# A change to a kernel

A Trainium2 kernel in Tile. Each change is traced through the code before it is run; then its result is given, and at the end why.

## The inputs

From the reference program:

~~~python
D_MODEL = 2048
BATCH = 1
SEQ = 512
DEPTH = 1
N_META = 16
CHUNK = 64
BLOCK = 128
PAD = BLOCK - N_META
CONV_W = 4
EPS = 1e-6
NEG = -1e30
DN_HEADS = 6
DN_DK = 128
DN_DV = 128
GLA_HEADS = 5
GLA_DK = 64
GLA_DV = 128
GLA_RANK = 16
GLA_NORMALIZER = 16.0
FOX_HEADS = 5
FOX_D = 128
DN_W = DN_HEADS * DN_DV
DN_KW = DN_HEADS * DN_DK
GLA_KW = GLA_HEADS * GLA_DK
GLA_W = GLA_HEADS * GLA_DV
FOX_W = FOX_HEADS * FOX_D
MIX_W = DN_W + GLA_W + FOX_W
DN_CONV_CH = 2 * DN_KW + DN_W
COL_SIZES = (DN_KW, DN_KW, DN_W, DN_W, DN_HEADS, DN_HEADS,
             GLA_KW, GLA_KW, GLA_W, GLA_W, GLA_RANK,
             FOX_W, FOX_W, FOX_W, FOX_W, FOX_HEADS)
IN_COLS = sum(COL_SIZES)
kernel_name = 'hymba_style_deltanet_gla_fox_hybrid'
_drawn_inputs = setup_inputs
def setup_inputs(seed: int = 0) -> dict:
    key = jax.random.key(seed)
    ks = jax.random.split(key, 16)
    f32 = jnp.float32
    x = jax.random.normal(ks[0], (BATCH, SEQ, D_MODEL), f32)
    meta_tokens = jax.random.normal(ks[1], (N_META, D_MODEL), f32)
    norm_w = 1.0 + 0.02 * jax.random.normal(ks[2], (DEPTH, D_MODEL), f32)
    w_in = jax.random.normal(ks[3], (DEPTH, D_MODEL, IN_COLS), f32) * D_MODEL ** -0.5
    conv_w = jax.random.normal(ks[4], (DEPTH, CONV_W, DN_CONV_CH), f32) * CONV_W ** -0.5
    a_log = jnp.log(jax.random.uniform(ks[5], (DEPTH, DN_HEADS), f32, 1.0, 16.0))
    dt = jnp.exp(jax.random.uniform(ks[6], (DEPTH, DN_HEADS), f32, math.log(1e-3), math.log(1e-1)))
    dt_bias = dt + jnp.log(-jnp.expm1(-dt))
    dn_norm_w = 1.0 + 0.02 * jax.random.normal(ks[7], (DEPTH, DN_DV), f32)
    w_gk2 = jax.random.normal(ks[8], (DEPTH, GLA_RANK, GLA_KW), f32) * GLA_RANK ** -0.5
    b_gk = 0.1 * jax.random.normal(ks[9], (DEPTH, GLA_KW), f32)
    gla_norm_w = 1.0 + 0.02 * jax.random.normal(ks[10], (DEPTH, GLA_DV), f32)
    b_f = 2.0 + 0.5 * jax.random.normal(ks[11], (DEPTH, FOX_HEADS), f32)
    w_out = jax.random.normal(ks[12], (DEPTH, MIX_W, D_MODEL), f32) * (MIX_W ** -0.5) * (2 * DEPTH) ** -0.5
    final_norm_w = 1.0 + 0.02 * jax.random.normal(ks[13], (D_MODEL,), f32)
    return {'x': x, 'meta_tokens': meta_tokens, 'norm_w': norm_w, 'w_in': w_in, 'conv_w': conv_w,
            'a_log': a_log, 'dt_bias': dt_bias, 'dn_norm_w': dn_norm_w, 'w_gk2': w_gk2,
            'b_gk': b_gk, 'gla_norm_w': gla_norm_w, 'b_f': b_f, 'w_out': w_out,
            'final_norm_w': final_norm_w}
def setup_inputs(seed=0):
    import zlib
    import numpy as np
    out = dict(_drawn_inputs(seed))
    spreads = {}
    factors = {'norm_w': 4.449,
     'a_log': 4.117,
     'dn_norm_w': 8.0,
     'b_gk': 5.891,
     'gla_norm_w': 8.0,
     'b_f': 4.113,
     'final_norm_w': 2.774}
    for name, (base, spread) in spreads.items():
        noise = np.random.default_rng([zlib.crc32(name.encode()), seed]).standard_normal(out[name].shape)
        drawn = base * np.exp(spread * noise) if base else spread * noise
        out[name] = jnp.asarray(drawn.astype(out[name].dtype))
    for name, factor in factors.items():
        out[name] = (out[name] * factor).astype(out[name].dtype)
    return out
~~~

## The kernel

This version passes the check below. Parts that the changes do not touch are left out, as marked.

~~~python
from contextlib import ExitStack
import concourse.bass as bass
import concourse.tile as tile
from concourse import mybir
from concourse._compat import with_exitstack
from concourse.masks import make_identity
F32 = mybir.dt.float32
F32R = mybir.dt.float32r
I32 = mybir.dt.int32
U8 = mybir.dt.uint8
BF16 = mybir.dt.bfloat16
AF = mybir.ActivationFunctionType
# ... lines 13 to 15 left out
P = 128
D = 2048
KT = D // P
NM = 16
S = 512
T = NM + S
HT = T // 2
NB = S // P
EPS = 1e-6
H = 3
NN = NB * H
BIG = 1e30
LOW = -87.0
DN_HEADS, GLA_HEADS, FOX_HEADS = 6, 5, 5
R0 = 32
R1 = R0 + 17
def _cols():
# ... lines 33 to 37 left out
    def add(key, cols):
# ... lines 39 to 63 left out
def tile_hybrid_trunk(ctx, tc, xT, xtok, mtok, w_gate, w_in, w_out, consts, lmask, fin_w, out, dbg=None):
    nc = tc.nc
    ctx.enter_context(nc.allow_low_precision("operands are split exactly into two parts"))
# ... lines 67 to 89 stand in the diff
        if name in dbg:
            nc.sync.dma_start(out=dbg[name], in_=ap)
    ident = cst.tile([P, P], F32, name="ident")
# ... lines 93 to 95 left out
    eps_c = cst.tile([P, 1], F32, name="eps_c")
# ... lines 97 to 100 left out
    nwc, cwc = cpk[:, 0:16], cpk[:, 16:88].rearrange("p (b w) -> p b w", w=4)
# ... lines 102 to 108 left out
    dnws = cst.tile([P, 1], F32, name="dnws")
# ... lines 110 to 115 left out
    def load_half(src, name):
        raw = wp.tile([P, 1024], F32, tag="raw", name=f"raw{name}")
        nc.sync.dma_start(out=raw, in_=src)
        hi = wp.tile([P, 1024], F32R, tag="hi", name=f"whi{name}")
        lo = wp.tile([P, 1024], F32R, tag="lo", name=f"wlo{name}")
        split(raw, hi, lo)
        return hi, lo
    def split(raw, hi, lo):
        with tc.high_priority(offset=1000000):
# ... lines 125 to 131 stand in the diff
        for j in range(n):
            k = k0 + j
            for wt, xx in ((hi, xh), (hi, xl), (lo, xh)):
# ... lines 135 to 169 left out
    def x_sums(q):
        a, b = xs[q], xs[q + 4]
        L, R = slice(0, HT), slice(HT, T)
# ... lines 173 to 193 left out
        raw, hi, lo = (t[:, i % 2] for t in fw_[i // 2])
# ... lines 195 to 227 left out
    V.tensor_tensor(out=rsc, in0=ssq[:, :, 0], in1=ssq[:, :, 1], op=ALU.add)
    A.activation(rsc, rsc, AF.Ln, scale=1.0 / D, bias=eps_c)
    A.activation(rsc, rsc, AF.Exp, scale=-0.5)
# ... lines 231 to 246 left out
        V.tensor_tensor(out=w3[:, :, 64:], in0=r3, in1=w3[:, :, 0:64].bitcast(F32), op=ALU.subtract)
        wg.append(w3)
    def evac(parts, dst, off=0, rows=slice(0, P), scale=None):
        for p_, t0, n in parts:
# ... lines 251 to 256 left out
    def silu(dst, src, name, alloc=None):
        n = src.shape[-1]
        t = (row if alloc is None else alloc)(f"st{name}")[:, :n]
        G.tensor_scalar_max(t, src, LOW)
        A.activation(t, t, AF.Exp, scale=-1.0)
        A.activation(t, t, AF.Ln, bias=1.0)
# ... lines 263 to 268 stand in the diff
        z = (row if alloc is None else alloc)(f"z{kind}{h}")[:, :T]
        V.tensor_tensor(out=z[:, :S], in0=p_, in1=rstd[:, t0 : t0 + n], op=ALU.mult)
        if t is None:
            t = zrow(f"zs{kind}{h}")[:, :S]
# ... lines 273 to 279 stand in the diff
        for xx in (xh, xl):
            for a in range(2):
                PE.matmul(pgate[a][:, :HT], wg[k // 8][:, k % 8, :], xx[k][:, a * HT : (a + 1) * HT],
                          start=(k == 0 and xx is xh), stop=(k == KT - 1 and xx is xl))
    for a in range(2):
        h_ = slice(a * HT, (a + 1) * HT)
        g2 = zrow(f"g2{a}", (64, HT))
        A.copy(g2, pgate[a][64:, :HT])
# ... lines 288 to 294 stand in the diff
    spill = {}
    xpart = lambda k0, s: tuple((lambda j, t=t: t[k0 + j][:, s]) for t in (xh, xl))
    tpart = lambda d, s: tuple((lambda j, w=w: d[j // 2][w][:, j % 2, s]) for w in range(2))
    L, R = slice(0, HT), slice(HT, T)
    RHS = {1: xpart(0, L), 2: xpart(8, L), 3: xpart(8, R), 4: tpart(tb_, L), 5: tpart(ta, L), 6: tpart(tb_, R),
           7: tpart(ta, R)}
    def operand(src, name):
        hi = wp.tile([P, 1024], F32R, tag="hi", name=f"whi{name}")
        lo = wp.tile([P, 1024], F32R, tag="lo", name=f"wlo{name}")
        A.copy(hi, src)
        V.tensor_tensor(out=lo, in0=src, in1=hi.bitcast(F32), op=ALU.subtract)
        return hi, lo
    def product(n, ps, w, first):
        hi, lo = w
# ... lines 309 to 316 left out
    class Pair:
# ... lines 318 to 322 left out
            t = wp.tile([P, 1024], F32, tag="raw", name=f"pr{self.i}{blk}{half}") if raw else \
# ... lines 324 to 326 left out
        def p1(self):
            i = self.i
# ... lines 329 to 335 stand in the diff
            a12, a21, a22 = self.load(0, 1, True), self.load(1, 0, False), self.load(1, 1, False)
            y, z = self.bank(f"py{i}"), self.bank(f"pz{i}")
# ... lines 338 to 361 left out
    pairs = [Pair(i) for i in range(len(PAIRS))] + [None]
    pairs[0].p1()
# ... lines 364 to 371 stand in the diff
    gw = six.tile([P, 3, T], F32, tag="six", name="gw")
# ... lines 373 to 378 stand in the diff
        V.tensor_scalar(gt[gr], misc[gr], mcc[gr, 0:1], mcc[gr, 1:2], ALU.add, ALU.mult)
        V.scalar_tensor_tensor(out=ga[gr], in0=gt[gr], scalar=-1.0, in1=gt[gr], op0=ALU.mult, op1=ALU.min)
        A.activation(ga[gr], ga[gr], AF.Exp)
        A.activation(ga[gr], ga[gr], AF.Ln, bias=1.0)
        V.scalar_tensor_tensor(out=gt[gr], in0=gt[gr], scalar=0.0, in1=ga[gr], op0=ALU.min, op1=ALU.subtract)
# ... lines 384 to 387 left out
        pt = psm.tile([P, 512], F32, tag="m", name="ptg")
        for b in range(NB):
            PE.transpose(pt[:, b * 17 : b * 17 + 17], ga[gr, NM + b * P : NM + (b + 1) * P], ident[gr, gr])
# ... lines 391 to 396 stand in the diff
        t0 = 0 if meta else NM
        pb = row(f"pb{blk}")
        if meta:
# ... lines 400 to 406 stand in the diff
        silu(dst[:, t0:], c, f"c{blk}")
    def bsl(b):
        return slice(NM + b * P, NM + (b + 1) * P)
    def dn_keys(g):
        st = {}
        hs = range(H * g, H * g + H)
        kT = six.tile([P, H, T], F32, tag="six", name=f"kT{g}")
        for j, h in enumerate(hs):
            conv_silu(("dk", h), 6 + h, kT[:, j])
# ... lines 416 to 430 stand in the diff
            ts = slice(0, NM) if b == 4 else bsl(b)
            pk = psm.tile([P, 512], F32, tag="m", name=f"pk{g}{b}")
            for j in range(H):
                PE.transpose(pk[:r, j * P : (j + 1) * P], kT[:, j, ts], ident)
# ... lines 435 to 454 stand in the diff
            V.tensor_tensor(out=c(nb2), in0=c(tmp), in1=c(br), op=ALU.mult)
            V.scalar_tensor_tensor(out=c(tmp), in0=c(nb2), scalar=-1.0, in1=c(br), op0=ALU.mult, op1=ALU.mult)
            V.tensor_copy(c(br), c(nb2))
# ... lines 458 to 460 left out
        for b in (4, 0, 1, 2, 3):
            r = NM if b == 4 else P
            ts = slice(0, NM) if b == 4 else bsl(b)
            pg = psm.tile([P, 512], F32, tag="m", name=f"pg{g}{b}")
# ... lines 465 to 554 stand in the diff
        br = st["br"]
        for j in range(H):
            h = H * g + j
            v = row(f"v{h}")[:, :T]
            conv_silu(("dv", h), 12 + h, v)
            pv = psm.tile([P, 512], F32, tag="m", name=f"pv{h}")
# ... lines 561 to 579 stand in the diff
        ym = t15(f"ym{g}")
        A.copy(ym[:NM], py[:NM, : H * P].rearrange("p (h d) -> p h d", h=H))
# ... lines 582 to 657 stand in the diff
        pv = psm.tile([P, 512], F32, tag="m", name=f"pv{name}")
        for b in range(NB):
            PE.transpose(pv[:, b * P : (b + 1) * P], v[:, bsl(b)], ident)
# ... lines 661 to 664 left out
    kts, qts, ats = [], [], []
    def gla_pair(p):
        R = P if p < 2 else 64
        ne = 2 if p < 2 else 1
        qk = six.tile([P, 3, T], F32, tag="six", name=f"gqk{p}")
        kT, qT, gc = qk[:R, 0], qk[:R, 1], qk[:R, 2]
# ... lines 671 to 677 left out
        vt = six.tile([P, 2, S], F32, tag="six", name=f"gvt{p}")
# ... lines 679 to 688 left out
        V.scalar_tensor_tensor(out=t, in0=u, scalar=-1.0, in1=u, op0=ALU.mult, op1=ALU.min)
        A.activation(t, t, AF.Exp)
        A.activation(t, t, AF.Ln, bias=1.0)
        V.scalar_tensor_tensor(out=u, in0=u, scalar=0.0, in1=t, op0=ALU.min, op1=ALU.subtract)
# ... lines 693 to 698 left out
        at = ats[0]
# ... lines 700 to 707 left out
            d = wk.tile([P, S], F32, tag="gd", name=f"gdd{p}{li}")[:R]
# ... lines 709 to 749 left out
        V.tensor_tensor(out=d4, in0=g4[:, :, P - 1 : P].to_broadcast([R, NB, P]), in1=g4, op=ALU.subtract)
        A.activation(dd, dd, AF.Exp, scale=SC)
        G.tensor_tensor(out=d4, in0=d4, in1=k4, op=ALU.mult)
        kdt = row(f"kdt{p}")[:, :S].rearrange("p (b d) -> p b d", b=NB)
        pk = psm.tile([P, 512], F32, tag="m", name=f"pkd{p}")
# ... lines 755 to 758 left out
        V.tensor_tensor(out=dm, in0=gc[:, NM - 1 : NM].to_broadcast([R, NM]), in1=gc[:, :NM], op=ALU.subtract)
        A.activation(dm, dm, AF.Exp, scale=SC)
        V.tensor_tensor(out=dm, in0=dm, in1=kT[:, :NM], op=ALU.mult)
        pm = psm.tile([P, 512], F32, tag="m", name=f"pgm{p}")
# ... lines 763 to 767 left out
        G.tensor_tensor(out=qd, in0=qd, in1=qT[:, NM:], op=ALU.mult)
        eg = wk.tile([P, NB], F32, tag="geg", name=f"geg{p}")[:R]
        A.activation(eg, g4[:, :, P - 1], AF.Exp, scale=SC)
        p0 = psm.tile([P, 512], F32, tag="m", name=f"pg0{p}")
# ... lines 772 to 774 left out
        sst = wk.tile([P, P], F32, tag="gst", bufs=5, name=f"gs0{p}")[:R]
        A.copy(sst, p0[:R, :P])
        ss = [sst]
# ... lines 778 to 786 left out
        po = [psm.tile([P, 512], F32, tag="m", name=f"pgo{p}{e}") for e in range(ne)]
# ... lines 788 to 801 left out
                sq = wk.tile([P, P], BF16, tag="sq", name=f"gsq{p}{b}{e}")
# ... lines 803 to 815 left out
    def fox_head(h):
        qk = six.tile([P, 3, T], F32, tag="six", name=f"fqk{h}")
        kT, qT = qk[:, 0], qk[:, 2]
# ... lines 819 to 821 left out
        pv = psm.tile([P, 512], F32, tag="m", name=f"pvf{h}")
# ... lines 823 to 827 left out
        V.tensor_tensor(out=vlo, in0=pv, in1=vhi.bitcast(F32), op=ALU.subtract)
# ... lines 829 to 835 left out
        V.tensor_tensor(out=vm[:, 1], in0=pw[:, :P], in1=vm[:, 0].bitcast(F32), op=ALU.subtract)
        fetch(("fq", h), qT[:, NM:])
        cc = six.tile([P, 2 * T + S], F32, tag="six", name=f"fc{h}")
        z = wk.tile([P, S], F32, tag="gd", name=f"fz{h}") if h < 2 else cc[:, T + S : T + 2 * S]
# ... lines 840 to 843 left out
        G.affine_select(out=cm, in_=cb[:, NM:].rearrange("p (b t) -> p b t", b=NB), pattern=[[0, NB], [-1, P]],
                        base=0, channel_multiplier=1, compare_op=ALU.is_ge, fill=BIG)
# ... lines 846 to 850 left out
        hi, lo = (six.tile([P, 3, T], F32R, tag="six", name=f"fp{n}{h}") for n in ("hi", "lo"))
        p3 = t15(f"fp3{h}", (P, P))
        for b in range(NB):
            m = NM + b * P
            ts = bsl(b)
            pa = psm.tile([P, 512], F32, tag="m", name=f"pfa{h}{b}")
# ... lines 857 to 885 left out
        po = psm.tile([P, 512], F32, tag="m", name=f"pfo{h}")
        for jb in range(3):
            js, qs = slice(jb * P, (jb + 1) * P), slice(jb * P, S)
            for i, (v_, p_) in enumerate(((vhi, hi), (vhi, lo), (vlo, hi))):
                PE.matmul(po[:, qs], v_[:, js], p_[:, jb, qs], start=(jb + i == 0), stop=False)
        PE.matmul(po[:, 3 * P :], v3, p3, start=False, stop=False)
# ... lines 892 to 903 stand in the diff
    def late_q(kind, h, scale):
        t = zrow(f"q{kind}{h}")[:, :S]
        for p_, t0, n in inproj((kind, h), meta=False):
# ... lines 907 to 910 left out
    for h in range(GLA_HEADS):
        late_z("gz", h)
# ... lines 913 to 932 stand in the diff
        oh, ol = oparts[i]
        for n, (o_, w_) in enumerate(((oh, hi), (oh, lo), (ol, hi))):
            PE.matmul(p_, o_[:, s], w_, start=(first and n == 0), stop=(last and n == 2), **kw)
    LAST = 10
    halves = lambda w: [[t[:, j * 512 : (j + 1) * 512] for t in w] for j in range(2)]
    acc, wl = {}, {}
    def load_last(kp):
        raw = wp.tile([P, 1024], F32, tag="raw", name=f"rawl{kp}")
        nc.sync.dma_start(out=raw, in_=w_out[3, kp])
        wl[kp] = []
        for j in range(2):
            hi, lo = part(f"wlh{kp}{j}"), part(f"wll{kp}{j}")
            split(raw[:, j * 512 : (j + 1) * 512], hi, lo)
            wl[kp].append((hi, lo))
    def add(tb, cc, p_, c=slice(0, 512)):
        a = acc[tb, cc][:, c]
        V.tensor_tensor(out=a, in0=a, in1=p_[:, c], op=ALU.add)
    ss = wk.tile([P, 4, 5], F32, tag="fss", bufs=1, name="fss")
    rr = wk.tile([P, 4], F32, tag="frs", bufs=1, name="frs")
    def square(tb, cc, c=slice(0, 512), n=0):
        sq = row(f"sqf{tb}{cc}{n}")
        A.activation(sq[:, c], acc[tb, cc][:, c], AF.Square, accum_out=ss[:, tb, cc + n : cc + n + 1])
    def weigh(tb, cc):
        G.tensor_tensor(out=acc[tb, cc], in0=acc[tb, cc], in1=fw[cc], op=ALU.mult)
    def run(po_, cc, kp, first, last):
# ... lines 958 to 961 left out
    def sums(cc, k0, k1):
        pc = [psb.tile([P, 512], F32, tag="b", name=f"pa{cc}{k0}{tb}") for tb in range(4)]
        for kp in range(k0, k1):
# ... lines 965 to 980 stand in the diff
        split_o(i)
    for cc in range(4):
        sums(cc, 3, 5)
# ... lines 984 to 987 left out
    for cc in range(3):
        sums(cc, 5, 8)
        for tb in range(4):
# ... lines 991 to 997 stand in the diff
        for tb in range(4):
            weigh(tb, cc)
    pc = [psb.tile([P, 512], F32, tag="b", name=f"pz{tb}") for tb in range(4)]
    for tb in range(4):
        cuts = 2 if tb == 3 else 1
        for n in range(cuts):
            c = slice(512 // cuts * n, 512 // cuts * (n + 1))
            p_ = psm.tile([P, 512], F32, tag="m", name="pz") if n else pc[tb]
            for i in range(LAST, KT):
                hi, lo = wl[i // 2][i % 2]
# ... lines 1008 to 1012 left out
        A.activation(r, r, AF.Ln, scale=1.0 / D, bias=eps_c)
        A.activation(r, r, AF.Exp, scale=-0.5)
        for cc in (0, 1, 2, 3):
# ... lines 1016 to 1071 left out
~~~

## The check

Each version is built for the chip and then run in the instruction-level simulator with its race detector on. The run must end, and the outputs must be finite and agree with the reference within bounds. A version can fail by a data race, a semaphore race, a deadlock, NaN or inf, wrong values, a read of memory that it has not written, or a refusal by the build. The simulator fills memory that was never written with NaN and refuses most reads of bytes that still belong to an earlier tile. Tile gives a tile its slot at its first write; tiles of one tag take their slots in the order in which the code first writes them, while other ready work may be reordered; a deadlock over slots is found when the kernel is built.

## Change 1, to the kernel above

~~~diff
--- before.py
+++ after.py
@@ -67,23 +67,24 @@
     dbg = dbg or {}
     pool = lambda n, b, **kw: ctx.enter_context(tc.tile_pool(name=n, bufs=b, **kw))
     cst = pool("cst", 1)
-    hp = pool("hp", 2 * KT)
     wp = pool("wp", 2)
-    zp = pool("zp", 11)
+    zp = pool("zp", 5)
+    xpool = ExitStack()
+    hp = xpool.enter_context(tc.tile_pool(name="hp", bufs=2 * KT, side="right"))
     psb = pool("psb", 4, space=PSUM)
     psm = pool("psm", 4, space=PSUM)
     drp = pool("drp", 1, space=DRAM)
     early = ExitStack()
     tp = early.enter_context(tc.tile_pool(name="tp", bufs=16))
-    pa = early.enter_context(tc.tile_pool(name="pa", bufs=5))
+    pa = early.enter_context(tc.tile_pool(name="pa", bufs=8))
     def zrow(name, shape=(P, T), dt=F32):
         return zp.tile(list(shape), dt, tag="zs", name=name)
     def wide(name, shape=(P, 2, T), dt=F32):
         return pa.tile(list(shape), dt, tag="pa", name=name)
     def row(name, dt=F32):
-        return wk.tile([P, 3 + T], dt, tag="row", bufs=7, name=name)
+        return wk.tile([P, 3 + T], dt, tag="row", bufs=nrow, name=name)
     def t15(name, shape=(P, H, P), dt=F32):
-        return wk.tile(list(shape), dt, tag="t15", bufs=6, name=name)
+        return wk.tile(list(shape), dt, tag="t15", bufs=n15, name=name)
     V, A, G, PE = nc.vector, nc.scalar, nc.gpsimd, nc.tensor
     A.preload_act_table_set("natural_log_exp_and_others")
     def dump(name, ap):
@@ -125,7 +126,7 @@
             A.copy(hi, raw)
             V.tensor_tensor(out=lo, in0=raw, in1=hi.bitcast(F32), op=ALU.subtract)
     def part(name, n=512):
-        return hp.tile([P, T], F32R, tag="x", name=name)[:, :n]
+        return hp.tile([P, n], F32R, tag="x", name=name)
     xh, xl = {}, {}
     rstd = cst.tile([P, T], F32, name="rstd")
     def inproj_part(ps, parts, k0, n, hi, lo, m=P):
@@ -263,6 +264,10 @@
         A.activation(t, t, AF.Exp, scale=-1.0)
         V.tensor_tensor(out=dst, in0=src, in1=t, op=ALU.mult)
     zs = {}
+    dzs = [drp.tile([H, P, S], F32, name=f"dzs{g}") for g in range(2)]
+    def dn_gate(h):
+        gate_z("dz", h, alloc=zrow)
+        nc.gpsimd.dma_start(out=dzs[h // H][h % H], in_=zs["dz", h])
     def gate_z(kind, h, t=None, alloc=None):
         parts = inproj((kind, h), meta=False)
         p_, t0, n = parts[0]
@@ -273,7 +278,7 @@
         silu(t, z[:, :S], f"{kind}{h}", alloc)
         zs[kind, h] = t
     for h in range(NF):
-        gate_z("dz", h, alloc=zrow)
+        dn_gate(h)
     misc = cst.tile([64, T], F32, name="misc")
     pgate = [psb.tile([P, 512], F32, tag="b", name=f"pgate{a}") for a in range(2)]
     for k in range(KT):
@@ -288,7 +293,7 @@
         V.tensor_tensor(out=g2, in0=pgate[a][:64, :HT], in1=g2, op=ALU.add)
         V.tensor_tensor(out=misc[:, h_], in0=g2, in1=rstd[:64, h_], op=ALU.mult)
     for h in range(NF, DN_HEADS):
-        gate_z("dz", h, alloc=zrow)
+        dn_gate(h)
     PAIRS = [((w, h), (w, h + 1)) for w in ("dk", "dv", "dq") for h in range(0, DN_HEADS, 2)] \
         + [(("gk", 0), ("gk", 1)), (("gv", 0), ("gv", 1)), (("gv", 2), ("gv", 3)), (("gv", 4), ("gk", 2))] \
         + [(("fk", h), ("fv", h)) for h in range(FOX_HEADS)]
@@ -329,7 +334,8 @@
             self.a11 = self.load(0, 0, True)
             self.x = self.bank(f"px{i}")
             product(1, self.x, operand(self.a11, f"p{i}1"), True)
-            self.u = [zrow(f"u{i}{n}") for n in range(2)]
+            u = wide(f"u{i}")
+            self.u = [u[:, n] for n in range(2)]
             A.copy(self.u[0][:, L], self.x[:, :HT])
         def rest(self, follow):
             i, x, u, a11 = self.i, self.x, self.u, self.a11
@@ -364,8 +370,10 @@
     for i in range(len(PAIRS)):
         pairs[i].rest(pairs[i + 1])
     early.close()
-    six = ctx.enter_context(tc.tile_pool(name="six", bufs=8, reuse_waits="tile"))
-    wk = ctx.enter_context(tc.tile_pool(name="wk", bufs=2, reuse_waits="tile"))
+    mid = ExitStack()
+    six = mid.enter_context(tc.tile_pool(name="six", bufs=10, reuse_waits="tile"))
+    wk = mid.enter_context(tc.tile_pool(name="wk", bufs=2, reuse_waits="tile"))
+    nrow, n15 = 5, 12
     def fetch(key, dst, rows=slice(0, P)):
         nc.sync.dma_start(out=dst, in_=spill[key][rows])
     gr = slice(R0, R1)
@@ -373,6 +381,8 @@
     scm, gt, ga = gw[:, 0], gw[:, 1], gw[:, 2]
     gd = drp.tile([17, T], F32, name="gd")
     gcol = cst.tile([P, 5, 17], F32, name="gcol")
+    ngcol = cst.tile([P, 5, 17], F32, name="ngcol")
+    G.memset(gcol, 0.0)
     def gates():
         esc = cst.tile([P, 1], F32, name="esc")
         A.activation(esc[gr], mcc[gr, 2:3], AF.Exp)
@@ -391,6 +401,7 @@
         PE.transpose(pt[:NM, 4 * 17 : 5 * 17], ga[gr, 0:NM], ident[gr, gr])
         V.tensor_copy(gcol[:, 0:4, :], pt[:, : 4 * 17].rearrange("p (b r) -> p b r", b=4))
         V.tensor_copy(gcol[:NM, 4, :], pt[:NM, 4 * 17 : 5 * 17])
+        V.tensor_scalar_mul(ngcol, gcol, -1.0)
     gates()
     dump("gcol", gcol[:, 0:4])
     def conv_silu(key, blk, dst, meta=True):
@@ -400,7 +411,7 @@
             G.memset(pb[:, 0:3], 0.0)
         fetch(key, pb[:, 3:])
         c = row(f"cv{blk}")[:, t0:T]
-        V.tensor_scalar_mul(c, pb[:, t0:T], cwc[:, blk, 0:1])
+        A.activation(c, pb[:, t0:T], AF.Copy, scale=cwc[:, blk, 0:1])
         for w in range(1, 4):
             V.scalar_tensor_tensor(out=c, in0=pb[:, t0 + w : w + T], scalar=cwc[:, blk, w : w + 1], in1=c,
                                    op0=ALU.mult, op1=ALU.add)
@@ -416,15 +427,22 @@
         gb = six.tile([P, H, T], F32, tag="six", name=f"gb{g}")
         nc.scalar.dma_start(out=gb, in_=gd[6 + H * g : 6 + H * g + H, :].partition_broadcast(P))
         kd = six.tile([P, NN, P], F32, tag="six", name=f"kd{g}")
-        at = six.tile([P, NN, P], F32, tag="six", name=f"at{g}")
         an = six.tile([P, NN, P], F32, tag="six", name=f"an{g}")
         sk = wk.tile([P, 5, H], F32, tag="sk", name=f"sk{g}")
         kdm = t15(f"kdm{g}", (NM, H, P))
-        anm = wk.tile([NM, H, NM], F32, tag="anm", bufs=1, name=f"anm{g}")
-        atm = wk.tile([NM, H, NM], F32, tag="atm", bufs=1, name=f"atm{g}")
+        anm = wk.tile([NM, H, NM], F32, tag="anm", name=f"anm{g}")
         cols = wk.tile([P, 4, 5, H], F32, tag="cols", name=f"cols{g}")
         nb2, br, nbg, tmp = (cols[:, i] for i in range(4))
-        gcl = lambda b, j: gcol[:NM if b == 4 else P, b, 6 + H * g + j : 6 + H * g + j + 1]
+        lb = gcol[:, :, H * g : H * g + H]
+        gg = gcol[:, :, 6 + H * g : 6 + H * g + H]
+        ng = lambda b, j: ngcol[:NM if b == 4 else P, b, 6 + H * g + j : 6 + H * g + j + 1]
+        dl = wk.tile([P, 5, H], F32, tag="dl", name=f"dl{g}")
+        G.memset(dl, 0.0)
+        last = gb[:, :, NM - 1 :: P].rearrange("p h i -> p i h")
+        V.tensor_tensor(out=dl[:, 0:4], in0=last[:, 1:5], in1=gg[:, 0:4], op=ALU.subtract)
+        V.tensor_tensor(out=dl[:NM, 4:5], in0=last[:NM, 0:1], in1=gg[:NM, 4:5], op=ALU.subtract)
+        V.tensor_scalar_min(dl, dl, 0.0)
+        A.activation(dl, dl, AF.Exp)
         G.memset(sk, 1.0)
         for b in (4, 0, 1, 2, 3):
             r = NM if b == 4 else P
@@ -435,20 +453,11 @@
             for j in range(H):
                 sq = wk.tile([P, P], BF16, tag="sq", name=f"sqk{g}{b}{j}")
                 A.activation(sq[:r], pk[:r, j * P : (j + 1) * P], AF.Square, accum_out=sk[:r, b, j : j + 1])
-            e = at[:, b * H : b * H + H, :] if b < 4 else atm
-            for j in range(H):
-                V.tensor_scalar(e[:r, j, :], gb[:r, j, ts], gcl(b, j), 0.0, ALU.subtract, ALU.min)
-            A.activation(e, e, AF.Exp)
             for j in range(H):
                 dst = kd[:, b * H + j, :] if b < 4 else kdm[:, j, :]
-                V.tensor_scalar_mul(dst, pk[:r, j * P : (j + 1) * P], e[:r, j, r - 1 : r])
-            if b < 4:
-                G.affine_select(out=e, in_=e, pattern=[[0, H], [1, P]], base=0, channel_multiplier=-1,
-                                compare_op=ALU.is_ge, fill=0.0)
+                A.activation(dst, pk[:r, j * P : (j + 1) * P], AF.Copy, scale=dl[:r, b, j : j + 1])
         A.activation(tmp, sk, AF.Ln, bias=eps_c)
         A.activation(br, tmp, AF.Exp, scale=-0.5)
-        lb = gcol[:, :, H * g : H * g + H]
-        gg = gcol[:, :, 6 + H * g : 6 + H * g + H]
         for sl, r in ((slice(0, 4), P), (slice(4, 5), NM)):
             c = lambda t: t[:r, sl, :]
             A.activation(c(tmp), c(lb), AF.Exp)
@@ -465,90 +474,91 @@
             e2 = t15(f"e2{g}{b}")
             for j in range(H):
                 PE.matmul(pg[:r, j * r : (j + 1) * r], kT[:, j, ts], kT[:, j, ts], start=True, stop=True)
-                V.tensor_scalar(e2[:r, j, :r], gb[:r, j, ts], gcl(b, j), 0.0, ALU.subtract, ALU.max)
+                A.activation(e2[:r, j, :r], gb[:r, j, ts], AF.Relu, bias=ng(b, j))
             A.activation(e2[:r, :, :r], e2[:r, :, :r], AF.Exp, scale=-1.0)
+            G.affine_select(out=e2[:r, :, :r], in_=e2[:r, :, :r], pattern=[[0, H], [-1, r]], base=0,
+                            channel_multiplier=1, compare_op=ALU.is_gt, fill=0.0)
             for j in range(H):
                 dst = an[:, b * H + j, :] if b < 4 else anm[:, j, :]
                 V.scalar_tensor_tensor(out=dst, in0=pg[:r, j * r : (j + 1) * r], scalar=nb2[:r, b, j : j + 1],
                                        in1=e2[:r, j, :r], op0=ALU.mult, op1=ALU.mult)
-        st.update(kT=kT, kd=kd, at=at, an=an, kdm=kdm, anm=anm, br=br, nbg=nbg)
+        st.update(kT=kT, kd=kd, an=an, kdm=kdm, anm=anm, br=br, nbg=nbg)
         return st
-    def dn_inverse(g, st):
-        an, anm = st["an"], st["anm"]
-        ab = six.tile([NN * 4 + H, 1024], F32, tag="six", name=f"ab{g}")
+    def dn_inverse(sts):
+        N4, M0, MR = NN * 4, 2 * NN * 4, 2 * NN * 4 + 2 * H
+        ab = six.tile([MR, 1024], F32, tag="six", name="ab")
         G.memset(ab, 0.0)
-        scr = drp.tile([NN * 4, 1024], F32, tag="scr", name=f"scr{g}", bufs=2)
-        for r in range(4):
-            nc.scalar.dma_start(
-                out=scr.rearrange("(n r) (a c) -> r a n c", r=4, a=32)[r],
-                in_=an[32 * r : 32 * r + 32, :, 32 * r : 32 * r + 32])
-        scm_ = drp.tile([NM, H, NM], F32, tag="scm", name=f"scmeta{g}", bufs=2)
-        nc.scalar.dma_start(out=scm_, in_=anm)
-        nc.scalar.dma_start(out=ab[0 : NN * 4, :], in_=scr)
+        scr = drp.tile([2 * N4, 1024], F32, name="scr")
+        scm_ = drp.tile([NM, 2 * H, NM], F32, name="scmeta")
+        for g, st in enumerate(sts):
+            for r in range(4):
+                nc.scalar.dma_start(
+                    out=scr[N4 * g : N4 * g + N4].rearrange("(n r) (a c) -> r a n c", r=4, a=32)[r],
+                    in_=st["an"][32 * r : 32 * r + 32, :, 32 * r : 32 * r + 32])
+            nc.scalar.dma_start(out=scm_[:, H * g : H * g + H], in_=st["anm"])
+        nc.scalar.dma_start(out=ab[0:M0, :], in_=scr)
         nc.scalar.dma_start(
-            out=ab[NN * 4 : NN * 4 + H, :].rearrange("h (a c) -> h a c", a=32)[:, 0:NM, 0:NM],
+            out=ab[M0:MR, :].rearrange("h (a c) -> h a c", a=32)[:, 0:NM, 0:NM],
             in_=scm_.rearrange("a h c -> h a c"))
+        G.memset(ab[:, 0:1024:33], 1.0)
         a3 = ab.rearrange("p (a c) -> p a c", a=32)
         for j in range(1, 31):
             m = 31 - j
-            t = wk.tile([NN * 4 + H, 256], F32, tag="ot", bufs=1, name=f"ot{g}_{j}")
+            t = wk.tile([MR, 256], F32, tag="ot", bufs=1, name=f"ot{j}")
             t3 = t[:, : m * j].rearrange("p (a c) -> p a c", a=m)
-            V.tensor_tensor(out=t3, in0=a3[:, j + 1 :, j : j + 1].to_broadcast([NN * 4 + H, m, j]),
-                            in1=a3[:, j : j + 1, 0:j].to_broadcast([NN * 4 + H, m, j]), op=ALU.mult)
+            V.tensor_tensor(out=t3, in0=a3[:, j + 1 :, j : j + 1].to_broadcast([MR, m, j]),
+                            in1=a3[:, j : j + 1, 0:j].to_broadcast([MR, m, j]), op=ALU.mult)
             V.tensor_tensor(out=a3[:, j + 1 :, 0:j], in0=a3[:, j + 1 :, 0:j], in1=t3, op=ALU.add)
-        G.affine_select(out=a3, in_=a3, pattern=[[1, 32], [-1, 32]], base=0, channel_multiplier=0,
-                        compare_op=ALU.is_gt, fill=0.0)
-        G.affine_select(out=a3, in_=a3, pattern=[[1, 32], [-1, 32]], base=0, channel_multiplier=0,
-                        compare_op=ALU.not_equal, fill=1.0)
-        sc2 = drp.tile([NN * 4 + H, 1024], F32, tag="sc2", name=f"sc2{g}", bufs=2)
+        sc2 = drp.tile([MR, 1024], F32, name="sc2")
         nc.scalar.dma_start(out=sc2, in_=ab)
-        iv = six.tile([P, 4, NN, 32], F32, tag="six", name=f"iv{g}")
-        xc, uc, m1, l1 = (iv[:, i] for i in range(4))
-        nc.scalar.dma_start(out=xc, in_=sc2[0 : NN * 4].rearrange("(n r) (a c) -> (r a) n c", r=4, a=32))
-        xm = wk.tile([32, H, 32], F32, tag="xm", bufs=1, name=f"xm{g}")
-        nc.scalar.dma_start(out=xm, in_=sc2[NN * 4 : NN * 4 + H].rearrange("h (a c) -> a h c", a=32))
-        um = wk.tile([32, H, 32], F32, tag="um", bufs=1, name=f"um{g}")
-        V.transpose(um.rearrange("p h c -> p (h c)"), xm.rearrange("p h c -> p (h c)"))
-        V.transpose(uc.rearrange("p n c -> p (n c)"), xc.rearrange("p n c -> p (n c)"))
-        pm = psm.tile([P, NN, 32], F32, tag="m", name=f"pm{g}")
-        for n in range(NN):
+        for g, st in enumerate(sts):
+            an = st["an"]
+            xc, uc, m1, l1 = (t15(f"{n}{g}", (P, NN, 32)) for n in ("xc", "uc", "m1", "l1"))
+            nc.scalar.dma_start(out=xc, in_=sc2[N4 * g : N4 * g + N4].rearrange("(n r) (a c) -> (r a) n c", r=4, a=32))
+            xm = wk.tile([32, H, 32], F32, tag="xm", bufs=1, name=f"xm{g}")
+            nc.scalar.dma_start(out=xm, in_=sc2[M0 + H * g : M0 + H * g + H].rearrange("h (a c) -> a h c", a=32))
+            um = wk.tile([32, H, 32], F32, tag="um", name=f"um{g}")
+            V.transpose(um.rearrange("p h c -> p (h c)"), xm.rearrange("p h c -> p (h c)"))
+            V.transpose(uc.rearrange("p n c -> p (n c)"), xc.rearrange("p n c -> p (n c)"))
+            pm = psm.tile([P, NN, 32], F32, tag="m", name=f"pm{g}")
+            for n in range(NN):
+                for q in range(2):
+                    lo_, hi_ = slice(64 * q, 64 * q + 32), slice(64 * q + 32, 64 * q + 64)
+                    PE.matmul(pm[lo_, n, :], an[hi_, n, lo_], uc[hi_, n, :], start=True, stop=True)
             for q in range(2):
-                lo_, hi_ = slice(64 * q, 64 * q + 32), slice(64 * q + 32, 64 * q + 64)
-                PE.matmul(pm[lo_, n, :], an[hi_, n, lo_], uc[hi_, n, :], start=True, stop=True)
-        for q in range(2):
-            A.copy(m1[64 * q : 64 * q + 32], pm[64 * q : 64 * q + 32])
-        pl = psm.tile([P, NN, 32], F32, tag="m", name=f"pl{g}")
-        for n in range(NN):
+                A.copy(m1[64 * q : 64 * q + 32], pm[64 * q : 64 * q + 32])
+            pl = psm.tile([P, NN, 32], F32, tag="m", name=f"pl{g}")
+            for n in range(NN):
+                for q in range(2):
+                    lo_, hi_ = slice(64 * q, 64 * q + 32), slice(64 * q + 32, 64 * q + 64)
+                    PE.matmul(pl[lo_, n, :], xc[lo_, n, :], m1[lo_, n, :], start=True, stop=True)
+                    PE.matmul(pl[hi_, n, :], m1[lo_, n, :], xc[lo_, n, :], start=True, stop=True)
+            A.copy(l1, pl)
+            uf = six.tile([P, NN, P], F32, tag="six", name=f"uf{g}")
+            G.memset(uf, 0.0)
+            for r in range(4):
+                s = slice(32 * r, 32 * r + 32)
+                A.copy(uf[s, :, s], uc[s])
             for q in range(2):
-                lo_, hi_ = slice(64 * q, 64 * q + 32), slice(64 * q + 32, 64 * q + 64)
-                PE.matmul(pl[lo_, n, :], xc[lo_, n, :], m1[lo_, n, :], start=True, stop=True)
-                PE.matmul(pl[hi_, n, :], m1[lo_, n, :], xc[lo_, n, :], start=True, stop=True)
-        A.copy(l1, pl)
-        uf = six.tile([P, NN, P], F32, tag="six", name=f"uf{g}")
-        G.memset(uf, 0.0)
-        for r in range(4):
-            s = slice(32 * r, 32 * r + 32)
-            A.copy(uf[s, :, s], uc[s])
-        for q in range(2):
-            V.tensor_copy(uf[64 * q : 64 * q + 32, :, 64 * q + 32 : 64 * q + 64], l1[64 * q : 64 * q + 32])
-        for q in range(2):
-            ns = range(q * 6, q * 6 + 6)
-            nsl = slice(q * 6, q * 6 + 6)
-            b64 = t15(f"b64{g}{q}", (64, 6, 64))
-            G.memset(b64, 0.0)
-            V.tensor_copy(b64[0:32, :, 0:32], xc[0:32, nsl])
-            V.tensor_copy(b64[32:64, :, 32:64], xc[32:64, nsl])
-            V.tensor_copy(b64[32:64, :, 0:32], l1[32:64, nsl])
-            pn = psm.tile([64, 6, 64], F32, tag="m", name=f"pn{g}{q}")
-            for n in ns:
-                PE.matmul(pn[:, n - q * 6, :], an[64:128, n, 0:64], uf[64:128, n, 64:128], start=True, stop=True)
-            m2 = t15(f"m2{g}{q}", (64, 6, 64))
-            A.copy(m2, pn)
-            pu = psm.tile([64, 6, 64], F32, tag="m", name=f"pu{g}{q}")
-            for n in ns:
-                PE.matmul(pu[:, n - q * 6, :], b64[:, n - q * 6, :], m2[:, n - q * 6, :], start=True, stop=True)
-            V.tensor_copy(uf[0:64, q * 6 : q * 6 + 6, 64:128], pu)
-        st.update(um=um, uf=uf)
+                V.tensor_copy(uf[64 * q : 64 * q + 32, :, 64 * q + 32 : 64 * q + 64], l1[64 * q : 64 * q + 32])
+            for q in range(2):
+                ns = range(q * 6, q * 6 + 6)
+                nsl = slice(q * 6, q * 6 + 6)
+                b64 = t15(f"b64{g}{q}", (64, 6, 64))
+                G.memset(b64, 0.0)
+                V.tensor_copy(b64[0:32, :, 0:32], xc[0:32, nsl])
+                V.tensor_copy(b64[32:64, :, 32:64], xc[32:64, nsl])
+                V.tensor_copy(b64[32:64, :, 0:32], l1[32:64, nsl])
+                pn = psm.tile([64, 6, 64], F32, tag="m", name=f"pn{g}{q}")
+                for n in ns:
+                    PE.matmul(pn[:, n - q * 6, :], an[64:128, n, 0:64], uf[64:128, n, 64:128], start=True, stop=True)
+                m2 = t15(f"m2{g}{q}", (64, 6, 64))
+                A.copy(m2, pn)
+                pu = psm.tile([64, 6, 64], F32, tag="m", name=f"pu{g}{q}")
+                for n in ns:
+                    PE.matmul(pu[:, n - q * 6, :], b64[:, n - q * 6, :], m2[:, n - q * 6, :], start=True, stop=True)
+                V.tensor_copy(uf[0:64, q * 6 : q * 6 + 6, 64:128], pu)
+            st.update(um=um, uf=uf)
     def dn_values(g, st):
         vp = six.tile([P, NN, P], F32, tag="six", name=f"vp{g}")
         vpm = t15(f"vpm{g}", (NM, H, P))
@@ -561,19 +571,17 @@
             for b in range(NB):
                 PE.transpose(pv[:, b * P : (b + 1) * P], v[:, bsl(b)], ident)
             for b in range(NB):
-                V.tensor_scalar_mul(vp[:, b * H + j, :], pv[:, b * P : (b + 1) * P], br[:, b, j : j + 1])
+                A.activation(vp[:, b * H + j, :], pv[:, b * P : (b + 1) * P], AF.Copy, scale=br[:, b, j : j + 1])
             pv2 = psm.tile([P, 512], F32, tag="m", name=f"pvm{h}")
             PE.transpose(pv2[:NM, :P], v[:, 0:NM], ident)
-            V.tensor_scalar_mul(vpm[:, j, :], pv2[:NM, :P], br[:NM, 4, j : j + 1])
+            A.activation(vpm[:, j, :], pv2[:NM, :P], AF.Copy, scale=br[:NM, 4, j : j + 1])
         st.update(vp=vp, vpm=vpm)
     def dn_queries(g, st):
         qT = six.tile([P, H, T], F32, tag="six", name=f"qT{g}")
         for j in range(H):
             conv_silu(("dq", H * g + j), H * g + j, qT[:, j], meta=False)
         st["qT"] = qT
-    def dn_mix(g, st):
-        kT, kd, at, uf, qT, vp = (st[k] for k in ("kT", "kd", "at", "uf", "qT", "vp"))
-        br, nbg = st["br"], st["nbg"]
+    def dn_state(g, st):
         py = psm.tile([P, 512], F32, tag="m", name=f"pym{g}")
         for j in range(H):
             PE.matmul(py[:NM, j * P : (j + 1) * P], st["um"][:NM, j, :NM], st["vpm"][:, j, :], start=True, stop=True)
@@ -582,76 +590,80 @@
         p0 = psm.tile([P, 512], F32, tag="m", name=f"ps0{g}")
         for j in range(H):
             PE.matmul(p0[:, j * P : (j + 1) * P], st["kdm"][:, j, :], ym[:NM, j, :], start=True, stop=True)
-        sst = t15(f"s0{g}")
-        A.copy(sst, p0[:, : H * P].rearrange("p (h d) -> p h d", h=H))
-        sq_ = wk.tile([P, NB, H], F32, tag="sqq", name=f"sqq{g}")
-        so_ = wk.tile([P, NB, H], F32, tag="soo", name=f"soo{g}")
-        f_ = wk.tile([P, 2, NB, H], F32, tag="ff", name=f"ff{g}")
-        for b in range(NB):
-            ts = bsl(b)
-            p1 = psm.tile([P, 512], F32, tag="m", name=f"pa{g}{b}")
-            p2 = psm.tile([P, 512], F32, tag="m", name=f"pq{g}{b}")
+        st["s"] = t15(f"s0{g}")
+        A.copy(st["s"], p0[:, : H * P].rearrange("p (h d) -> p h d", h=H))
+        st["sq"] = wk.tile([P, NB, H], F32, tag="sqq", name=f"sqq{g}")
+        st["so"] = wk.tile([P, NB, H], F32, tag="soo", name=f"soo{g}")
+        st["f"] = wk.tile([P, 2, NB, H], F32, tag="ff", name=f"ff{g}")
+    def dn_block(g, st, b):
+        kT, kd, uf, qT, vp, nbg = (st[k] for k in ("kT", "kd", "uf", "qT", "vp", "nbg"))
+        sst, sq_, so_, f_ = (st[k] for k in ("s", "sq", "so", "f"))
+        ts = bsl(b)
+        eg, at, zg = t15(f"eg{g}{b}"), t15(f"at{g}{b}"), t15(f"zg{g}{b}")
+        nc.scalar.dma_start(out=eg, in_=gd[6 + H * g : 6 + H * g + H, ts].partition_broadcast(P))
+        nc.sync.dma_start(out=zg, in_=dzs[g][:, :, b * P : (b + 1) * P].rearrange("h p t -> p h t"))
+        for j in range(H):
+            A.activation(at[:, j], eg[:, j], AF.Relu, scale=-1.0, bias=gcol[:, b, 6 + H * g + j : 7 + H * g + j])
+        A.activation(at, at, AF.Exp, scale=-1.0)
+        G.affine_select(out=at, in_=at, pattern=[[0, H], [1, P]], base=0, channel_multiplier=-1,
+                        compare_op=ALU.is_ge, fill=0.0)
+        A.activation(eg, eg, AF.Exp)
+        egl = wk.tile([P, H], F32, tag="egl", name=f"egl{g}{b}")
+        V.tensor_copy(egl, eg[:, :, P - 1])
+        G.tensor_tensor(out=eg, in0=eg, in1=qT[:, :, ts], op=ALU.mult)
+        p1 = psm.tile([P, 512], F32, tag="m", name=f"pa{g}{b}")
+        p2 = psm.tile([P, 512], F32, tag="m", name=f"pq{g}{b}")
+        for j in range(H):
+            PE.matmul(p1[:, j * P : (j + 1) * P], kT[:, j, ts], qT[:, j, ts], start=True, stop=True)
+        for j in range(H):
+            PE.transpose(p2[:, j * P : (j + 1) * P], qT[:, j, ts], ident)
+            sq = wk.tile([P, P], BF16, tag="sq", name=f"sqq{g}{b}{j}")
+            A.activation(sq, p2[:, j * P : (j + 1) * P], AF.Square, accum_out=sq_[:, b, j : j + 1])
+        V.tensor_tensor(out=at, in0=p1[:, : H * P].rearrange("p (h d) -> p h d", h=H), in1=at, op=ALU.mult)
+        pk = psm.tile([P, 512], F32, tag="m", name=f"pks{g}{b}")
+        for j in range(H):
+            PE.matmul(pk[:, j * P : (j + 1) * P], kT[:, j, ts], sst[:, j, :], start=True, stop=True)
+        z = t15(f"zz{g}{b}")
+        for j in range(H):
+            V.scalar_tensor_tensor(out=z[:, j, :], in0=pk[:, j * P : (j + 1) * P], scalar=nbg[:, b, j : j + 1],
+                                   in1=vp[:, b * H + j, :], op0=ALU.mult, op1=ALU.add)
+        py = psm.tile([P, 512], F32, tag="m", name=f"py{g}{b}")
+        for j in range(H):
+            PE.matmul(py[:, j * P : (j + 1) * P], uf[:, b * H + j, :], z[:, j, :], start=True, stop=True)
+        y = t15(f"y{g}{b}")
+        A.copy(y, py[:, : H * P].rearrange("p (h d) -> p h d", h=H))
+        if b < NB - 1:
+            pn = psm.tile([P, 512], F32, tag="m", name=f"psn{g}{b}")
             for j in range(H):
-                PE.matmul(p1[:, j * P : (j + 1) * P], kT[:, j, ts], qT[:, j, ts], start=True, stop=True)
+                PE.matmul(pn[:, j * P : (j + 1) * P], kd[:, b * H + j, :], y[:, j, :], start=True, stop=True)
+            sn = t15(f"sn{g}{b}")
             for j in range(H):
-                PE.transpose(p2[:, j * P : (j + 1) * P], qT[:, j, ts], ident)
-                sq = wk.tile([P, P], BF16, tag="sq", name=f"sqq{g}{b}{j}")
-                A.activation(sq, p2[:, j * P : (j + 1) * P], AF.Square, accum_out=sq_[:, b, j : j + 1])
-            atb = at[:, b * H : b * H + H, :]
-            V.tensor_tensor(out=atb, in0=p1[:, : H * P].rearrange("p (h d) -> p h d", h=H), in1=atb, op=ALU.mult)
-            eg = t15(f"eg{g}{b}")
-            nc.scalar.dma_start(out=eg, in_=gd[6 + H * g : 6 + H * g + H, ts].partition_broadcast(P))
-            A.activation(eg, eg, AF.Exp)
-            egl = wk.tile([P, H], F32, tag="egl", name=f"egl{g}{b}")
-            V.tensor_copy(egl, eg[:, :, P - 1])
-            G.tensor_tensor(out=eg, in0=eg, in1=qT[:, :, ts], op=ALU.mult)
-            pk = psm.tile([P, 512], F32, tag="m", name=f"pks{g}{b}")
-            for j in range(H):
-                PE.matmul(pk[:, j * P : (j + 1) * P], kT[:, j, ts], sst[:, j, :], start=True, stop=True)
-            z = t15(f"zz{g}{b}")
-            for j in range(H):
-                V.scalar_tensor_tensor(out=z[:, j, :], in0=pk[:, j * P : (j + 1) * P], scalar=nbg[:, b, j : j + 1],
-                                       in1=vp[:, b * H + j, :], op0=ALU.mult, op1=ALU.add)
-            py = psm.tile([P, 512], F32, tag="m", name=f"py{g}{b}")
-            for j in range(H):
-                PE.matmul(py[:, j * P : (j + 1) * P], uf[:, b * H + j, :], z[:, j, :], start=True, stop=True)
-            y = t15(f"y{g}{b}")
-            A.copy(y, py[:, : H * P].rearrange("p (h d) -> p h d", h=H))
-            if b < NB - 1:
-                pn = psm.tile([P, 512], F32, tag="m", name=f"psn{g}{b}")
-                for j in range(H):
-                    PE.matmul(pn[:, j * P : (j + 1) * P], kd[:, b * H + j, :], y[:, j, :], start=True, stop=True)
-                sn = t15(f"sn{g}{b}")
-                for j in range(H):
-                    V.scalar_tensor_tensor(out=sn[:, j, :], in0=sst[:, j, :], scalar=egl[:, j : j + 1],
-                                           in1=pn[:, j * P : (j + 1) * P], op0=ALU.mult, op1=ALU.add)
-            po = psm.tile([P, 512], F32, tag="m", name=f"po{g}{b}")
-            for j in range(H):
-                pj = po[:, j * P : (j + 1) * P]
-                PE.matmul(pj, at[:, b * H + j, :], y[:, j, :], start=True, stop=False)
-                PE.matmul(pj, eg[:, j, :], sst[:, j, :], start=False, stop=True)
-            for j in range(H):
-                sq = wk.tile([P, P], BF16, tag="sq", name=f"sqo{g}{b}{j}")
-                A.activation(sq, po[:, j * P : (j + 1) * P], AF.Square, accum_out=so_[:, b, j : j + 1])
-            f1, f2 = f_[:, 0, b, :], f_[:, 1, b, :]
-            A.activation(f1, sq_[:, b, :], AF.Ln, bias=eps_c)
-            A.activation(f2, f1, AF.Exp, scale=-1.0)
-            V.tensor_tensor(out=f2, in0=f2, in1=so_[:, b, :], op=ALU.mult)
-            A.activation(f2, f2, AF.Ln, scale=1.0 / (P * P), bias=eps_c)
-            V.tensor_tensor(out=f1, in0=f1, in1=f2, op=ALU.add)
-            A.activation(f1, f1, AF.Exp, scale=-0.5)
-            on = t15(f"on{g}{b}")
-            for j in range(H):
-                A.activation(on[:, j, :], po[:, j * P : (j + 1) * P], AF.Copy, scale=f1[:, j : j + 1])
-            pt = psm.tile([P, 512], F32, tag="m", name=f"pt{g}{b}")
-            for j in range(H):
-                PE.transpose(pt[:, j * P : (j + 1) * P], on[:, j, :], ident)
-            for j in range(H):
-                o = zs["dz", H * g + j][:, b * P : (b + 1) * P]
-                V.scalar_tensor_tensor(out=o, in0=pt[:, j * P : (j + 1) * P], scalar=dnws[:, 0:1], in1=o,
-                                       op0=ALU.mult, op1=ALU.mult)
-            if b < NB - 1:
-                sst = sn
+                V.scalar_tensor_tensor(out=sn[:, j, :], in0=sst[:, j, :], scalar=egl[:, j : j + 1],
+                                       in1=pn[:, j * P : (j + 1) * P], op0=ALU.mult, op1=ALU.add)
+            st["s"] = sn
+        po = psm.tile([P, 512], F32, tag="m", name=f"po{g}{b}")
+        for j in range(H):
+            pj = po[:, j * P : (j + 1) * P]
+            PE.matmul(pj, at[:, j, :], y[:, j, :], start=True, stop=False)
+            PE.matmul(pj, eg[:, j, :], sst[:, j, :], start=False, stop=True)
+        for j in range(H):
+            sq = wk.tile([P, P], BF16, tag="sq", name=f"sqo{g}{b}{j}")
+            A.activation(sq, po[:, j * P : (j + 1) * P], AF.Square, accum_out=so_[:, b, j : j + 1])
+        f1, f2 = f_[:, 0, b, :], f_[:, 1, b, :]
+        A.activation(f1, sq_[:, b, :], AF.Ln, bias=eps_c)
+        A.activation(f2, f1, AF.Exp, scale=-1.0)
+        V.tensor_tensor(out=f2, in0=f2, in1=so_[:, b, :], op=ALU.mult)
+        A.activation(f2, f2, AF.Ln, scale=1.0 / (P * P), bias=eps_c)
+        V.tensor_tensor(out=f1, in0=f1, in1=f2, op=ALU.add)
+        A.activation(f1, f1, AF.Exp, scale=-0.5)
+        on = t15(f"on{g}{b}")
+        for j in range(H):
+            A.activation(on[:, j, :], po[:, j * P : (j + 1) * P], AF.Copy, scale=f1[:, j : j + 1])
+        pt = psm.tile([P, 512], F32, tag="m", name=f"pt{g}{b}")
+        for j in range(H):
+            PE.transpose(pt[:, j * P : (j + 1) * P], on[:, j, :], ident)
+        V.scalar_tensor_tensor(out=kd[:, b * H : b * H + H, :], in0=pt[:, : H * P].rearrange("p (h d) -> p h d", h=H),
+                               scalar=dnws[:, 0:1], in1=zg, op0=ALU.mult, op1=ALU.mult)
     def tok_values(key, name, t512, t16):
         v = row(f"v{name}")[:, :T]
         fetch(key, v)
@@ -892,12 +904,19 @@
         for v_, p_ in ((0, mhi), (0, mlo), (1, mhi)):
             PE.matmul(po, vm[:, v_], p_, start=False, stop=v_ == 1)
         V.tensor_tensor(out=z, in0=po[:, :512], in1=z, op=ALU.mult)
+    sts = [dn_keys(g) for g in range(2)]
+    dn_inverse(sts)
     for g in range(2):
-        st = dn_keys(g)
-        dn_values(g, st)
-        dn_queries(g, st)
-        dn_inverse(g, st)
-        dn_mix(g, st)
+        dn_values(g, sts[g])
+    for g in range(2):
+        dn_queries(g, sts[g])
+    for g in range(2):
+        dn_state(g, sts[g])
+    for b in range(NB):
+        for g in range(2):
+            dn_block(g, sts[g], b)
+    for h in range(DN_HEADS):
+        zs["dz", h] = sts[h // H]["kd"].rearrange("p (b j) d -> p j b d", j=H)[:, h % H]
     def late_z(kind, h):
         gate_z(kind, h, alloc=zrow)
         keep((kind, h), zs[kind, h])
@@ -913,20 +932,15 @@
     for h in range(FOX_HEADS):
         late_q("fq", h, float(P) ** -0.5)
         late_z("fz", h)
-    kq = [six.tile([P, 3 * S], F32, tag="six", name=f"kq{i}") for i in range(2)]
-    for t in kq:
-        G.memset(t, 0.0)
-    kts += [kq[0][:, :S], kq[0][:, S : 2 * S]]
-    qts += [kq[0][:, 2 * S :], kq[1][:, :S]]
-    ats.append(kq[1][:, S:].rearrange("p (n t) -> p n t", t=P))
     heads = [("dz", h) for h in range(DN_HEADS)] + [("gz", h) for h in range(GLA_HEADS)] \
         + [("fz", h) for h in range(FOX_HEADS)]
     oparts = []
     def split_o(i):
         z = zs[heads[i]]
         hi, lo = part(f"oh{i}"), part(f"ol{i}")
-        A.copy(hi, z)
-        V.tensor_tensor(out=lo, in0=z, in1=hi.bitcast(F32), op=ALU.subtract)
+        v = (lambda t: t.rearrange("p (b d) -> p b d", b=NB)) if i < DN_HEADS else (lambda t: t)
+        A.copy(v(hi), z)
+        V.tensor_tensor(out=v(lo), in0=z, in1=v(hi).bitcast(F32), op=ALU.subtract)
         oparts.append((hi, lo))
     def mms(p_, hi, lo, i, tb, first, last, **kw):
         s = slice(tb * P, (tb + 1) * P)
@@ -965,16 +979,29 @@
             run(pc, cc, kp, kp == k0, kp == k1 - 1)
         for tb in range(4):
             add(tb, cc, pc[tb])
+    xpool.close()
+    hp = ctx.enter_context(tc.tile_pool(name="op", bufs=24, side="right", reuse_waits="tile"))
+    for i in range(6):
+        split_o(i)
+    mid.close()
+    accp = ctx.enter_context(tc.tile_pool(name="accp", bufs=16, reuse_waits="tile"))
+    six = ctx.enter_context(tc.tile_pool(name="six2", bufs=8, reuse_waits="tile"))
+    wk = ctx.enter_context(tc.tile_pool(name="wk2", bufs=2, reuse_waits="tile"))
+    nrow, n15 = 7, 6
+    kq = [six.tile([P, 3 * S], F32, tag="six", name=f"kq{i}") for i in range(2)]
+    for t in kq:
+        G.memset(t, 0.0)
+    kts += [kq[0][:, :S], kq[0][:, S : 2 * S]]
+    qts += [kq[0][:, 2 * S :], kq[1][:, :S]]
+    ats.append(kq[1][:, S:].rearrange("p (n t) -> p n t", t=P))
     for p in range(3):
         gla_pair(p)
     for h in range(FOX_HEADS):
         fox_head(h)
     for cc in range(4):
         for tb in range(4):
-            acc[tb, cc] = zrow(f"acc{cc}{tb}")[:, :S] if 4 * cc + tb < 8 else part(f"acc{cc}{tb}").bitcast(F32)
+            acc[tb, cc] = accp.tile([P, S], F32, tag="acc", name=f"acc{cc}{tb}")
             nc.scalar.dma_start(out=acc[tb, cc], in_=xtok[tb * P : (tb + 1) * P, cc * 512 : (cc + 1) * 512])
-    for i in range(6):
-        split_o(i)
     for cc in range(4):
         sums(cc, 0, 3)
     for i in range(6, 10):
@@ -991,7 +1018,7 @@
             square(tb, cc)
     fw = []
     for c in range(4):
-        f = part(f"fw{c}").bitcast(F32)
+        f = row(f"fw{c}")[:, :S]
         nc.scalar.dma_start(out=f, in_=fin_w[c * 512 : (c + 1) * 512].partition_broadcast(P))
         fw.append(f)
     for cc in range(3):
~~~

### Trace

1. The diff in order.
 - Pools: zp 11→5, pa 5→8; hp moves to the right side under `xpool`; `row` and `t15` take `nrow` and `n15`.
 - `part`: a tile of n columns.
 - dz gates spill to DRAM `dzs`; pair `u` becomes a `wide` tile.
 - `six` (10 bufs) and `wk` move into `mid`; `ngcol` is added and gcol zeroed.
 - `conv_silu` and `dn_values` use ScalarE Copy.
 - `dn_keys`: at, atm go; `dl` and a strict mask come in.
 - `dn_inverse`: both groups together, 102 rows.
 - `dn_mix` becomes `dn_state` and `dn_block`, the result written into kd.
 - dz entries become kd views; `split_o` rearranges.
 - `xpool.close()`, pool "op" (24), `mid.close()`, then accp, six2, wk2; fw goes to `row`.

2. Early pools. Does zp hang with 5? Each dz gate takes z, t and st from zrow, and t ends with its `dma_start` into dzs, so 3 are live. The six formerly held gates are gone. `u` costs one wide tile per pair, at most two overlapping by `pairs[0].p1()` and `rest(pairs[i + 1])`; pa gains 3. Bytes: zp loses 6·2112 = 12672, pa gains 3·4224 = 12672. Balanced.

3. `part` width: xh is sliced up to column 528. The old `[:, :n]` would have clipped at 512 unless the caller gave n=T, so that caller gives T. Closed.

4. `dl`. `gb[:, :, 15::128]` over 528 columns gives 15, 143, 271, 399, 527: five. For b=0 the old column was r-1 of 16..143, which is 143, equal to last[1]. Meta uses last[0]=15 on 16 rows. Rows 16 and up of column 4 hold the memset zero, so Exp sees written bytes. The min with 0 keeps Exp bounded. Same values as before.

5. `e2`: Relu(gb − gcol) equals the old max(…,0). ng for b=4 reads 16 rows; ngcol's copy reads all of gcol, whose meta rows above 16 are now covered by `G.memset(gcol, 0.0)`. The mask p−c>0 keeps strictly lower entries. Relu is filler in every table set (the Trainium skill, ScalarE page), so no missing-function garbage arises.

6. `dn_inverse`. N4=48, M0=96, MR=102; g=0 fills scr rows 0–47, g=1 rows 48–95, and meta goes to rows 96–101 of `ab`. `ab[:, 0:1024:33]` hits 0, 33, …, 1023: 32 diagonals. The loop reads column j below the diagonal and row j left of it (j=1: 30×1; j=15: 16×15=240 ≤ 256; j=30: 1×30), so setting the diagonal early changes nothing, and the upper part is already zero from step 5. anm has 2 buffers for its two held tiles.

7. six at 10 slots. Order: gw, kT0, gb0, kd0, an0, kT1, gb1, kd1, an1, ab: ten. uf0 needs one back: gw or gb0, whose readers are already written. After the inverse: kT, kd, uf, vp, qT for two groups = 10 live, with an, ab and gb released. The old version peaked at kT, kd, at, an, vp, qT, iv, uf = 8 of 8, so gw was not held there. It fits exactly.

8. t15 at 12. In a block: two states, plus eg, at, zg, z, y, sn, on = 9. Every release depends on lines of its own block, a state's on those of its group's next block. row at 5: v, pb, c, st = 4. No cycle.

9. `dn_block`. at = exp(−relu(gcol−eg)) equals exp(min(eg−gcol,0)). eg is overwritten by Exp after at's reads, tracked as write after read. kd block b is read by pn in the same block and overwritten at its end; no later block reads it. zg is loaded from dzs, written for every head earlier. `pt` in PSUM with zg in SBUF is a legal VectorE pair. The view "p (b j) d -> p j b d" matches b*H+j.

10. op at 24. Tiles 0–5: 12, 6–9: 8, total 20; then oh/ol 10–15 (12) and wl (3 kp · 4 = 12) make 24 live once 0–9 end. Where `load_last` is called is left out; at the end the count fits.

11. The close of `mid`: which tiles made from its pools are used afterwards? kd is read by `split_o` 0–5 before `mid.close()`. kq now comes from six2. But the body also runs, between `def add` and `def square`, `ss = wk.tile([P, 4, 5], F32, tag="fss", bufs=1, name="fss")` and `rr = wk.tile([P, 4], F32, tag="frs", ...)`. Those lines come ahead of `def sums`; the change binds the new `wk` only after `def sums`, after `mid.close()`. So ss and rr belong to the old wk.

12. Can ss get its slot before the close? Its first write is `accum_out=ss[:, tb, cc + n : cc + n + 1]` in `square`, called only after accumulations into acc, whose tiles come from accp, created after the close. No printed line writes ss earlier. Hence both tiles are first written when their pool has ended and six2 and wk2 have been laid over its space. Each function that calls `wk.tile` late sees the new pool, but these two handles were made once and keep the old one. No line closes this.

13. What follows from it? Asking for a slot in a closed pool can be refused at the build; if accepted, the bytes lie under accp, six2 or wk2 tiles, giving a read of another tile's bytes, or a wait cycle between ss's release and the tiles over it. The Trainium skill does not say which.

14. Remaining places. fw takes 4 of 7 row slots, leaving 3 for sqf. Space late: op 49152 + accp 32768 = 81920 against 67584 + 12672 = 80256, +1664, offset by the DN tags (ot alone 1024, um, xm, cols) that no longer sit in this wk. Nothing there outranks step 11.

15. Forecast: the arithmetic and slot counts hold, but ss and rr outlive their pool on every schedule. The likeliest first failure is a refusal at build for using a tile of a closed pool; an overlapping-tile read or a deadlock is next.

Verdict before the run: the build refuses it (chance of passing: 15 in 100).

### Result

The version deadlocked.

~~~text
DeadlockException: Deadlock detected!
Tile whio1_3_10236 (needed by I-10238, InstTensorCopy from kernel.py::126) is waiting for a slot of tag 'hi' of pool 'wp' (bufs=2); all of that tag's slots are held by whio0_3_10168, whio0_4_10198.
Tile rawo2_3_10302 (needed by I-10303, InstDMACopy from kernel.py::119) is waiting for a slot of tag 'raw' of pool 'wp' (bufs=2); all of that tag's slots are held by rawo1_3_10234, rawo1_4_10264.
If the tiles on a line above must be live at the same time, raise bufs= for their tag or give some of them another tag.
  line 1095, in kernel: with tile.TileContext(nc, schedule_with_timeline_sim=True) as tc:
~~~

## Trying a fix

Steps 11 to 13: `ss` and `rr` outlive `mid`. Likely a six2 or wk2 tile waits for their bytes, stalling `gla_pair`; whio0_3 and whio0_4 then keep both `hi` slots from whio1_3, and rawo1_3 and rawo1_4 keep `raw` from rawo2_3. Both tiles belong in the new `wk`.

~~~diff
--- before.py
+++ after.py
@@ -962,6 +962,4 @@
         a = acc[tb, cc][:, c]
         V.tensor_tensor(out=a, in0=a, in1=p_[:, c], op=ALU.add)
-    ss = wk.tile([P, 4, 5], F32, tag="fss", bufs=1, name="fss")
-    rr = wk.tile([P, 4], F32, tag="frs", bufs=1, name="frs")
     def square(tb, cc, c=slice(0, 512), n=0):
         sq = row(f"sqf{tb}{cc}{n}")
@@ -989,4 +987,6 @@
     wk = ctx.enter_context(tc.tile_pool(name="wk2", bufs=2, reuse_waits="tile"))
     nrow, n15 = 7, 6
+    ss = wk.tile([P, 4, 5], F32, tag="fss", bufs=1, name="fss")
+    rr = wk.tile([P, 4], F32, tag="frs", bufs=1, name="frs")
     kq = [six.tile([P, 3 * S], F32, tag="six", name=f"kq{i}") for i in range(2)]
     for t in kq:
~~~

Both statistics tiles get slots of their own in wk2, so no tile waits for bytes held until `square` has run. `square` looks `ss` up when called, after the new lines. The tiles need 80 and 16 bytes per partition before padding, so space should hold. A second fault in the late section, such as a slot count resting on left-out lines, could still show. Chance of passing: 70 in 100.

The patched version passed the check.

The run confirms that moving `ss` and `rr` to the new `wk` ends the deadlock; it was run in the check, not on a chip. Which later tile waited, and that `gla_pair` was where work stalled, stays likely: it rests on pool placement and left-out lines. The patch cures the fault for the check, adds no order and gives up nothing of the change.

## Why change 1 failed

The rule is that a tile gets its slot at its first write, so a handle made early keeps the pool that it was made from and takes its slot there only late. The rule on slots comes from the setup of the check. `ss` is first written in `square`, which runs on sums in `acc`, and those come after `mid.close()`. Before the change `wk` was entered on `ctx` and stayed open to the end of the kernel, so making both tiles ahead of `def sums` was harmless.

On a chip. The build stops while the instructions are being ordered, so no program exists and nothing reaches a chip.

The trace in hindsight. Steps 11 and 12 found the right lines and the right order. Step 13 named the wait cycle but left it open beside refusal and overlap read, and step 15 then put refusal first without a line to support it. The printed setup supports the cycle no less than a refusal: slots are given at first write, and a deadlock over slots is found when the kernel is built. Following `square` back through `sums(cc, 5, 8)` to the heads that `gla_pair` and `fox_head` make with tiles of `six2` and `wk2`, and those tiles back to the end of `mid`, likely closes a loop.

Step 8 says "No cycle" for `t15` and `row`, and the run of the patched version bears it out.

To carry over. When a change closes a pool midway and rebinds its name, list every tile handle made from the old binding and find its first write and its last use; one first written or still used after the close can deadlock the build, with the message naming an unrelated tag.
